# A change to a kernel

A Trainium2 kernel in raw Bass. Each change is traced through the code before it is run; then its result is given, and at the end why.

## The inputs

From the reference program:

~~~python
D_MODEL = 1024
BATCH = 1
SEQ = 512
DEPTH = 2
DEC_BATCH = 8
DEC_SEQ = 8
PAST_LEN = 512
PAGE_SIZE = 128
N_MIXERS = 2
N_NSA_LAYERS = (DEPTH + 1) // 2
N_GDN_LAYERS = DEPTH // 2
NSA_HEAD_DIM = 64
NSA_HEADS = D_MODEL // NSA_HEAD_DIM
NSA_KV_GROUPS = 4
NSA_Q_WIDTH = NSA_HEADS * NSA_HEAD_DIM
NSA_KV_WIDTH = NSA_KV_GROUPS * NSA_HEAD_DIM
NSA_N_KV = 6
NSA_CACHED = 4
NSA_IN = NSA_Q_WIDTH + NSA_N_KV * NSA_KV_WIDTH + 3 * NSA_HEADS
CMP_BLOCK = 32
CMP_STRIDE = 16
SEL_BLOCK = 64
SEL_TOP_N = 8
WINDOW = 512
NSA_Q_BLOCK = 64
FORCE_BONUS = 1e4
REL_BUCKETS = 32
REL_MAX_DIST = 128
GDN_HEAD_K = 128
GDN_HEAD_V = 128
GDN_QK_HEADS = D_MODEL // GDN_HEAD_K
GDN_V_HEADS = 2 * GDN_QK_HEADS
GDN_QK_W = GDN_QK_HEADS * GDN_HEAD_K
GDN_V_W = GDN_V_HEADS * GDN_HEAD_V
GDN_CONV = 4
GDN_CONV_CH = 2 * GDN_QK_W + GDN_V_W
GDN_IN = GDN_CONV_CH + GDN_V_W + 2 * GDN_V_HEADS
GDN_CHUNK = 64
FFN_HIDDEN = 4 * D_MODEL
RMS_EPS = 1e-6
NEG_INF = -1e30
~~~

The reference program's inputs, by name, type and shape:

~~~text
x_prompt: float32 [1, 512, 1024]
x_sample: float32 [8, 8, 1024]
cache_kv: float32 [1, 40, 128, 4, 4, 64]
cache_win: float32 [1, 8, 512, 2, 4, 64]
state_ssm: float32 [1, 8, 16, 128, 128]
state_conv: float32 [1, 8, 3, 4096]
page_table: int32 [8, 4]
rel_bias: float32 [32, 16]
norm_mix: float32 [2, 1024]
norm_ffn: float32 [2, 1024]
norm_final: float32 [1024]
nsa_w_in: float32 [1, 1024, 2608]
nsa_w_out: float32 [1, 1024, 1024]
nsa_cmp_w1: float32 [1, 2, 32, 64, 64]
nsa_cmp_w2: float32 [1, 2, 64, 64]
nsa_cmp_pe: float32 [1, 2, 32, 64]
gdn_w_in: float32 [1, 1024, 6176]
gdn_conv_w: float32 [1, 4, 4096]
gdn_a_log: float32 [1, 16]
gdn_dt_bias: float32 [1, 16]
gdn_norm_w: float32 [1, 128]
gdn_w_out: float32 [1, 2048, 1024]
ffn_w1: float32 [2, 1024, 4096]
ffn_w2: float32 [2, 4096, 1024]
~~~

## The kernel

This version passes the check below. Parts that the changes do not touch are left out, as marked.

~~~python
from contextlib import ExitStack
import numpy as np
import concourse.bass as bass
from concourse import mybir
F32 = mybir.dt.float32
I32 = mybir.dt.int32
ALU = mybir.AluOpType
ACT = mybir.ActivationFunctionType
AX = mybir.AxisListType.X
D = 1024
KD = D // 128
TP = 512
NSEQ, TD = 8, 8
TS = NSEQ * TD
T = TP + TS
PT = TP // 128
H, G, DH = 16, 4, 64
PAST, PAGE = 512, 128
NPG = PAST // PAGE
NC = 31
CB, CST = 32, 16
# ... lines 22 to 27 stand in the diff
SLOTS = 4
HT = T // 2
LREV = PAST + TD + 127
DMAX = PAST + TD - 1
NEAR = 383
ROW = 540
def constants():
# ... lines 35 to 54 left out
    out["cmp_mask"] = (q >= e).astype(np.float32).reshape(128, PT * NC)
    r = np.arange(128)
    out["group_sum"] = ((r[:, None] // 32 == r[None, :] // 32) & (r[:, None] % 8 == r[None, :] % 8)).astype(np.float32)
    out["win_mask"] = np.where(np.arange(8)[None, :] <= (r % 8)[:, None], NEG, 0).astype(np.float32)
# ... lines 59 to 64 left out
    dist = DMAX - np.arange(LREV)
# ... lines 66 to 68 left out
    oh = np.zeros((128, LREV), np.float32)
    oh[bucket, np.arange(LREV)] += 1
# ... lines 71 to 75 left out
CONST = constants()
# ... lines 77 to 86 left out
def release_semaphores(S, keep=()):
# ... lines 88 to 90 left out
    S.nc.all_engine_barrier(sem_only=True)
    S.held = kept
def keep_busy(S, times, bank, at=0):
# ... lines 94 to 113 left out
        self.S, self.kslots = S, kslots
# ... lines 115 to 120 left out
def dense_prefetch(sp, S, nxt, prev=None):
# ... lines 122 to 151 left out
def dense_products(pe, S, d, moving, between=None):
# ... lines 153 to 203 left out
def dense_chunks(eng, S, d, emit, after=None, ready=None):
# ... lines 205 to 235 left out
def norm_scalar(act, S, n, arrived=None):
# ... lines 237 to 245 left out
        for half in range(2):
# ... lines 247 to 249 left out
def norm_vector(dve, S, n, between=None):
# ... lines 251 to 261 left out
class Setup:
    def __init__(self, S, sb):
        self.table, self.line = sb("table", [64, 16]), sb("line", [16, LREV])
# ... lines 265 to 268 left out
        self.line_mm, self.line_sb = S.sem("line_mm"), S.sem("line_sb")
        self.line_out, self.bias_in = S.sem("line_out"), S.sem("bias_in")
        S.pages_in = S.sem("pages_in")
# ... lines 272 to 277 left out
def setup_loads(sp, S, u):
# ... lines 279 to 287 left out
    sp.dma_start(S.cst[:], S.dram["cst"]).then_inc(u.const_in, 16)
    sp.dma_start(S.gatew[:], S.dram["gate_w"]).then_inc(u.const_in, 16)
def setup_near_out(sp, S, u, first, count):
    near = S.near_dram[0:1, :]
    sp.wait_ge(u.line_sb, 2)
# ... lines 293 to 300 left out
def setup_bias_back(sp, S, u):
    sp.wait_ge(u.line_out, 96)
    near, rows = S.near_dram[0:1, :], S.rows_dram[0:1, :]
    sp.dma_start(S.toep[:], bass.AP(near.tensor, 127, [[NEAR - 1, 128], [128 * NEAR, H], [1, 256]])).then_inc(u.bias_in, 16)
    sp.dma_start(S.rowb[:], bass.AP(rows.tensor, TD - 1, [[ROW, 128], [1, PAST + TD]])).then_inc(u.bias_in, 16)
def setup_scalar(act, S, u, sq):
# ... lines 307 to 314 left out
    for k in range(KD):
        act.wait_ge(u.x_in[k], 16)
        if k % 2:
            S.nc.scalar.activation(S.xn[:, k], S.x[:, k], ACT.Copy, scale=S.normw[:, k:k + 1]).then_inc(u.weighted_odd, 1)
# ... lines 319 to 321 left out
def setup_gpsimd(pool, S, u, sq):
# ... lines 323 to 325 left out
    g.memset(u.table[BUCKETS:BUCKETS + 1, :], NEG).then_inc(u.table_set, 1)
# ... lines 327 to 334 left out
def setup_tensor(pe, S, u, sq):
# ... lines 336 to 339 left out
    nc.tensor.matmul(S.ps[0:16, 5, 0:LREV - 512], u.table[:], u.line_sel[:, 512:LREV], start=True,
# ... lines 341 to 345 left out
        for half in range(2):
            mm = nc.tensor.matmul(S.pairs[:, 3, half, :], S.ones[:], sq[:, k, half * HT:half * HT + HT], start=k == 0, stop=k > 0)
    mm.then_inc(u.summed, 1)
def setup_vector(dve, S, u, sq, sums):
# ... lines 350 to 357 left out
    for k in range(0, KD, 2):
        dve.wait_ge(u.x_in[k], 16)
        v.tensor_scalar(S.xn[:, k], S.x[:, k], S.normw[:, k:k + 1], None, ALU.mult).then_inc(u.weighted, 1)
        if k == KD - 2:
            for j in range(high + 1, KD):
# ... lines 363 to 370 stand in the diff
    sums(1)
    dve.wait_ge(u.root, 1)
    v.reciprocal(S.rstd[:, 1], S.rstd[:, 0]).then_inc(u.rstd, 1)
    dve.wait_ge(u.rstd, 1)
def nsa_in_stage(S):
    nc = S.nc
    NS = NSEQ + 1
    STR = PAST // CST
# ... lines 379 to 381 left out
    sem = S.sem
# ... lines 383 to 393 left out
    with ExitStack() as ctx:
        sb = lambda name, shape: ctx.enter_context(nc.sbuf_tensor(name, shape, F32))
# ... lines 396 to 399 left out
        bias = sb("cmp_bias", [128, 2])
# ... lines 401 to 408 left out
        toep = S.toep[:].rearrange("p h t -> p (h t)")
        wsum = toep[:, 0:3072].rearrange("p (b s c) -> p b s c", b=2, s=3)
        p1, p5, p6 = (toep[:, 3072 + HT * k:3072 + HT * k + HT] for k in range(3))
# ... lines 412 to 428 left out
        raw = [raw_a[:], S.x[:].rearrange("p k t -> p (k t)"), raw_b[:], raw_a[:]]
# ... lines 430 to 443 left out
        def _(sp):
# ... lines 445 to 447 left out
            sp.dma_start(S.x_dram[:], raw[1]).then_inc(x_out, 16)
# ... lines 449 to 508 left out
        def _(pe):
# ... lines 510 to 514 left out
            for n in range(1, NB):
                base = 4 * (n % 2)
                pe.wait_ge(d.loaded[n % SLOTS], 16 * (n // SLOTS + 1))
                for p in PRODUCTS:
                    if n == 1 and p == 1:
                        pe.wait_ge(setup.line_sb, 2)
# ... lines 521 to 609 left out
        def _(act):
# ... lines 611 to 642 left out
            def silu(u):
# ... lines 644 to 647 left out
                a_.activation(hid[:].rearrange("p (n c) -> p n c", c=NC),
                              total[:, 0:NS * STR].rearrange("p (n c) -> p n c", c=STR)[:, :, 0:NC], ACT.Silu,
                              bias=bias[:, u // 2:u // 2 + 1]).then_inc(silu_done, 1)
# ... lines 651 to 664 left out
        def _(dve):
            v = nc.vector
            def sum_weights(n):
# ... lines 668 to 672 left out
                v.tensor_tensor(quad[:, slot, 2], quad[:, slot, 0], quad[:, slot, 2], ALU.subtract).then_inc(w_summed, 1)
                dve.wait_ge(w_summed, 4 * n - 3)
                v.tensor_tensor(wsum[:, s2, 1], wsum[:, s2, 0], quad[:, slot, 0], ALU.subtract).then_inc(w_summed, 1)
                dve.wait_ge(w_summed, 4 * n - 1)
                v.tensor_tensor(wsum[:, s2, 2], quad[:, slot, 1], wsum[:, s2, 1], ALU.subtract).then_inc(w_summed, 1)
            def sums(part):
                if part == 0:
                    dve.wait_ge(setup.weighted, KD // 2)
                    dve.wait_ge(setup.weighted_odd, KD // 2)
                    v.tensor_tensor(x_sum[:, 0], xq[:, :, 1], xq[:, :, 0], ALU.subtract).then_inc(sum_set, 1)
                    dve.wait_ge(sum_set, 1)
                    v.tensor_tensor(x_sum[:, 1], xq[:, :, 3], x_sum[:, 0], ALU.subtract).then_inc(sum_set, 1)
                    sum_weights(1)
                else:
                    v.tensor_tensor(x_sum[:, 2], xq[:, :, 3], xq[:, :, 1], ALU.subtract).then_inc(sum_set, 1)
                    dve.wait_ge(sum_set, 2)
                    v.tensor_tensor(x_sum[:, 3], xq[:, :, 2], x_sum[:, 1], ALU.subtract).then_inc(sum_set, 1)
            setup_vector(dve, S, setup, sq, sums)
            def project(c):
                out = chunk(S.qkv, c)
                raw = out
# ... lines 694 to 700 stand in the diff
                a, b, c, e = (S.ps[:, 4 * (n % 2) + k, 0:HT] for k in range(4))
                after = lambda p: dve.wait_ge(d.product, 7 * (n - 1) + STEP[p])
                dve.wait_ge(p1_read, n)
                dve.wait_ge(p6_read, n)
# ... lines 705 to 753 left out
            for u in range(4):
# ... lines 755 to 757 left out
                for g in range(2):
# ... lines 759 to 763 left out
                    if u in (0, 2):
                        at = NS * STR
                        v.tensor_tensor(bias[h, u // 2:u // 2 + 1], S.ps[h, g, at:at + 1], shifted[h, at:at + 1], ALU.add
# ... lines 767 to 777 left out
def prompt_attention_stage(S):
    nc = S.nc
    NJ = PT * 4
    with ExitStack() as ctx:
        sb = lambda name, shape: ctx.enter_context(nc.sbuf_tensor(name, shape, F32))
        vtok = sb("vtok", [128, 2, PT, 256])
        BLOCKS = PT * (PT + 1) // 2
        flat_ring = S.ring[:].rearrange("p s c -> p (s c)")
# ... lines 786 to 791 stand in the diff
        cneg = sb("cneg", [128, PT * NC])
        csc = sb("csc", [128, PT, 2, 40])
        cprob = sb("cprob", [128, PT, 2, NC])
        cmax, csum, cfac = sb("cmax", [128, PT, 2]), sb("csum", [128, PT, 2]), sb("cfac", [128, PT, 2])
# ... lines 796 to 802 stand in the diff
        cmp_read, cstep, cexp, cready = sem("pa_cmp_read"), sem("pa_cstep"), sem("pa_cexp"), sem("pa_cready")
        cpv, o_done, o_out = sem("pa_cpv"), sem("pa_o_done"), sem("pa_o_out")
        S.keys_in, S.rows_in, S.blocks_in = ([sem(f"da_{k}_in{b}") for b in range(KV_BUFFERS)] for k in ("keys", "rows", "blocks"))
        block = ctx.enter_context(nc.Block(no_gpsimd_drain=True))
# ... lines 807 to 817 left out
        for job in range(NJ):
# ... lines 819 to 836 left out
        def score_bank(k, half):
            return SB2 + 2 * (k % 2) + half
        def unit(job, i, half):
            return (job * PT + i) * 2 + half + 1
# ... lines 841 to 847 left out
        def _(pool):
            nc.gpsimd.memset(csc[:], 0.0).then_inc(consts, 1)
            for job in range(NJ):
                pool.wait_ge(fac_set, job + 1)
                for half in range(2):
                    for i in range(PT - 1):
                        p = prob[job % 3][half][:, p_at(i):p_at(i) + width(i)]
                        nc.gpsimd.tensor_scalar(p, p, fac[:, job % 2, half, i:i + 1], None, ALU.mult).then_inc(scaled, 1)
        @block.tensor
        def _(pe):
# ... lines 858 to 865 left out
            def bank_free(k, half):
# ... lines 867 to 871 left out
                else:
                    pe.wait_ge(exped, unit(was[0], was[1], half))
            def qk(job, i):
                m, pair, _, br = heads(job)
                for half in range(2):
# ... lines 877 to 879 left out
                    nc.tensor.matmul(S.ps[:, score_bank(k, half), 0:width(i)], S.qkv[p, m, 128 * i:128 * i + 128],
                                     S.qkv[p, 12 + 4 * br + pair, 0:width(i)], start=True, stop=True).then_inc(score, 1)
            def cmp_scores(m):
                k = slot["cmp", m]
                for half in range(2):
# ... lines 885 to 890 left out
                    mm.then_inc(score, 1)
# ... lines 892 to 912 left out
            def times_v(job, j):
                m, pair, _, br = heads(job)
                for half in range(2):
                    pe.wait_ge(turned_out, chunk_no[job, half, min(j, 2)] + 1)
                    if br == 0 and j == 0 and m >= 2:
                        pe.wait_ge(o_out, m - 1)
                    mm = nc.tensor.matmul(S.ps[64 * half:64 * half + 64, OB + m % 2, 128 * j:TP],
                                          vtok[:, br, j, pair * 128 + 64 * half:][:, 0:64],
                                          turnedp[:, job % 2, half, pt_at(j):pt_at(j) + 128 * (PT - j)],
                                          start=br == 0 and j == 0, stop=br == 1 and j == PT - 1)
# ... lines 923 to 949 left out
        def _(act):
# ... lines 951 to 954 left out
            def exp(job, i):
                k = slot[job, i]
                for half in range(2):
                    act.wait_ge(maxed, unit(job, i, half))
                    if i == 0 and job >= 3:
                        act.wait_ge(turned, chunk_no[job - 3, half, 2] + 1)
                    if i == 0 and half == 0 and job >= 2:
# ... lines 962 to 968 stand in the diff
                to = pt_at(g)
                for half in range(2):
                    n = chunk_no[job, half, g]
                    act.wait_ge(turned, n + 1)
                    if job >= 2:
                        act.wait_ge(pv, job - 1)
                    nc.scalar.activation(turnedp[:, job % 2, half, to:to + cols], S.ps[:, TB + n % 2, 0:cols],
# ... lines 976 to 982 stand in the diff
                    act.wait_ge(turned, n + 1)
                    if m >= 1:
                        act.wait_ge(cpv, m)
# ... lines 986 to 993 left out
                        turned_copy(step - 2, s)
                if step % 2 == 1 and step < NJ:
                    cmp_turned(step // 2)
# ... lines 997 to 1003 stand in the diff
            neg3 = cneg[:].rearrange("p (i c) -> p i c", c=NC)
            def bias_max(job, i):
                m, pair, h0, br = heads(job)
# ... lines 1007 to 1022 stand in the diff
                c0 = m * 8
                sc = csc[:, :, :, 9:40]
                for half in range(2):
                    dve.wait_ge(score, 2 * k + half + 1)
                    if half == 0 and m >= 1:
                        dve.wait_ge(cready, m)
                    v.tensor_tensor(csc[:, :, half, 9:40], S.ps[:, score_bank(k, half), 0:128]
                                    .rearrange("p (i c) -> p i c", i=PT)[:, :, 0:NC], neg3, ALU.add).then_inc(cmp_read, 1)
                dve.wait_ge(cmp_read, 2 * m + 2)
                dve.sem_inc(cstep, 2)
                for half in range(2):
                    near = bass.AP(csc, half * 40, [[PT * 2 * 40, 128], [88, PT], [1, 16]])
# ... lines 1035 to 1041 stand in the diff
            def cmp_normal(m):
                _, pair, h0, _ = heads(2 * m)
                c0 = m * 8
                sc = csc[:, :, :, 9:40]
                dve.wait_ge(cexp, m + 1)
                v.tensor_tensor(sc, sc, mask4, ALU.mult).then_inc(cstep, 1)
                dve.wait_ge(cstep, c0 + 7)
                v.tensor_reduce(csum[:], sc, AX, ALU.add).then_inc(cstep, 1)
                dve.wait_ge(cstep, c0 + 8)
# ... lines 1051 to 1054 left out
                g = S.gates[:, 0:PT, :].rearrange("p i (h b) -> p i h b", b=3)[:, :, h0:h0 + 5:4, 0]
# ... lines 1056 to 1059 left out
                v.tensor_tensor(cprob[:], sc, cfac[:].unsqueeze(3).broadcast_to([128, PT, 2, NC]),
                                ALU.mult).then_inc(cready, 1)
            def factors(job):
                m, pair, h0, br = heads(job)
                f0 = m * 7 + 3 + 2 * br
                dve.wait_ge(exped, unit(job, PT - 1, 1))
# ... lines 1066 to 1069 left out
                g = S.gates[:, 0:PT, :].rearrange("p i (h b) -> p h i b", b=3)[:, h0:h0 + 5:4, :, 1 + br]
# ... lines 1071 to 1073 left out
                for half in range(2):
                    p = prob[job % 3][half][:, p_at(PT - 1):p_at(PT - 1) + width(PT - 1)]
# ... lines 1076 to 1093 left out
def kv_view(S, buffer):
    tile = (S.x[:].rearrange("p k t -> p (k t)")[:, 0:4096], S.ring[:, 2:4].rearrange("p s c -> p (s c)"),
            S.ring[:, 0:2].rearrange("p s c -> p (s c)"), S.toep[:].rearrange("p h d -> p (h d)"))[buffer]
# ... lines 1097 to 1109 left out
def decode_attention_stage(S):
    nc = S.nc
    WINDOWS = [(0, 1), (1, 1), (0, 0), (1, 0)] + [(n, br) for n in range(2, NSEQ) for br in (1, 0)]
    NW = len(WINDOWS)
    last = {n: max(w for w in range(NW) if WINDOWS[w][0] == n) for n in range(NSEQ)}
    with ExitStack() as ctx:
        sb = lambda name, shape: ctx.enter_context(nc.sbuf_tensor(name, shape, F32))
        sem = S.sem
        qc = sb("da_q", [128, NSEQ, 2, 32])
        vnew = sb("vnew", [TS, 2, 256])
        rowb_win = sb("rowb_win", [128, PAST])
# ... lines 1121 to 1126 stand in the diff
        imp1, imp, hit = sb("imp1", [128, NSEQ, 8]), sb("imp", [128, NSEQ, 8]), sb("hit", [128, NSEQ, 8])
        oc = sb("oc", [128, NSEQ, DH])
        sc = [sb(f"dsc{b}", [128, PAST + TS]) for b in range(3)]
        pt, ptn = sb("dpt", [128, 2, PAST]), sb("dptn", [TS, 2, 128])
        nmax, rsum, fac = sb("dnmax", [128, 2]), sb("drsum", [128, 3, 2]), sb("dfac", [128, 2])
        o1, o2 = sb("do1", [128, DH]), sb("do2", [128, 2, DH])
        A, TB, TN, OB, XB = 0, 2, 4, 5, 7
        vec, q_set, newb_set, news_set = sem("da_vec"), sem("da_q_set"), sem("da_newb_set"), sem("da_news_set")
# ... lines 1135 to 1142 stand in the diff
        block = ctx.enter_context(nc.Block(no_gpsimd_drain=True))
        out_d = S.dense["nsa_out"]
        @block.sync
        def _(sp):
# ... lines 1147 to 1158 left out
        @block.gpsimd
        def _(pool):
            g = nc.gpsimd
            for pair in range(2):
# ... lines 1163 to 1169 stand in the diff
            pool.wait_ge(news_set, 2)
            def new_scores(w):
                n, br = WINDOWS[w]
                if w >= 3:
                    pool.wait_ge(turned, w - 2)
                g.tensor_copy(sc[w % 3][:, PAST:PAST + TS], news[:, n, br, :]).then_inc(tail, 1)
            def selection(n):
                if n >= 2:
                    pool.wait_ge(cached, WINDOWS.index((n - 2, 0)) + 1)
                g.tensor_tensor(rowb_sel[:, n % 2, :].rearrange("p (b t) -> p b t", t=64),
                                S.rowb[:, 0:PAST].rearrange("p (b t) -> p b t", t=64),
                                hit[:, n, :].unsqueeze(2).broadcast_to([128, NBLK, 64]), ALU.add).then_inc(sel_set, 1)
# ... lines 1182 to 1191 left out
        def _(pe):
            rows = lambda g: slice(32 * g, 32 * g + 32)
            groups = [(g // 2, slice(64 * (g % 2), 64 * (g % 2) + 64), rows(g)) for g in range(4)]
            for br in range(2):
                for pr in range(2):
                    mm = nc.tensor.transpose(S.ps[0:TS, XB, (2 * br + pr) * 128:][:, 0:128],
                                             S.qkv[:, 14 + 4 * br + pr, TP:T], S.c("ident"))
            mm.then_inc(vn_mm, 1)
            keep_busy(S, 1, A)
# ... lines 1201 to 1212 left out
            def qk(w):
                n, br = WINDOWS[w]
                win_keys, _, pages = kv_view(S, n % KV_BUFFERS)
                if br:
# ... lines 1217 to 1219 left out
                if w >= 2:
                    pe.wait_ge(cached, w - 1)
                for pair, p, r in groups:
                    keys = win_keys[p, pair, :] if br else pages[p, :, 128 * pair:128 * pair + 128]
                    mm = nc.tensor.matmul(S.ps[r, A + w % 2, :], qc[p, n, pair, :], keys, start=True, stop=True)
                mm.then_inc(score, 1)
            def turn(w):
                pe.wait_ge(prob, w + 1)
# ... lines 1228 to 1232 left out
                nc.tensor.transpose(S.ps[0:TS, TN, 0:128], sc[w % 3][:, PAST:PAST + TS], S.c("ident")).then_inc(turned, 1)
            def times_v(w):
                n, br = WINDOWS[w]
# ... lines 1236 to 1240 left out
                if n >= 2:
                    pe.wait_ge(comb, n - 1)
                for j in range(NPG):
                    for g in range(4):
                        nc.tensor.matmul(S.ps[rows(g), OB + n % 2, 64 * br:64 * br + 64], pt[:, w % 2, 128 * j + 32 * g:128 * j + 32 * g + 32],
                                         vals[:, j, 64 * g:64 * g + 64], start=j == 0, stop=False, skip_group_check=True)
                for g in range(4):
                    mm = nc.tensor.matmul(S.ps[rows(g), OB + n % 2, 64 * br:64 * br + 64], ptn[:, w % 2, 32 * g:32 * g + 32],
                                          vnew[:, br, 64 * g:64 * g + 64], start=False, stop=True, skip_group_check=True)
                mm.then_inc(pv, 1)
            def turn_out(n):
                pe.wait_ge(comb, n + 1)
# ... lines 1253 to 1256 left out
            keep_busy(S, 3, A + 1)
            qk(1)
            pe.wait_ge(normal, 1)
            for n in range(NSEQ):
                mm = nc.tensor.transpose(S.ps[0:NC, TB + n // 4, 128 * (n % 4):128 * (n % 4) + 128], csc[:, n, :],
# ... lines 1262 to 1277 left out
            pe.wait_ge(news_set, 2)
# ... lines 1279 to 1289 left out
            keep_busy(S, 1, TB)
        @block.scalar
        def _(act):
            a_ = nc.scalar
# ... lines 1294 to 1306 stand in the diff
                if w >= 2:
                    act.wait_ge(pv, w - 1)
                a_.activation(pt[:, w % 2, :], S.ps[:, TB + w % 2, :], ACT.Copy).then_inc(turned_out, 1)
# ... lines 1310 to 1332 left out
        def _(dve):
            v = nc.vector
            ops = [0]
            def then(i):
                ops[0] += 1
                i.then_inc(vec, 1)
                dve.wait_ge(vec, ops[0])
            def scores(w):
                n, br = WINDOWS[w]
                s_ = sc[w % 3]
                dve.wait_ge(score, w + 1)
                if w >= 3:
# ... lines 1345 to 1360 stand in the diff
                dve.wait_ge(comb_step, 3 * n + 2)
                v.scalar_tensor_tensor(out=o1[:], in0=bank[:, 0:64], scalar=fac[:, 0:1], in1=oc[:, n, :],
                                       op0=ALU.mult, op1=ALU.add).then_inc(comb_step, 1)
# ... lines 1364 to 1366 left out
                v.scalar_tensor_tensor(out=o2[:], in0=bank[:, 64:128].unsqueeze(1).broadcast_to([128, 2, DH]), scalar=fac[:, 1:2],
                                       in1=o1[:].unsqueeze(1).broadcast_to([128, 2, DH]), op0=ALU.mult, op1=ALU.add
                                       ).then_inc(comb, 1)
            rowc = S.rowb[:, CB - 1:PAST:CST].unsqueeze(1).broadcast_to([128, NSEQ, NC])
            per_n = lambda k, m: cst[:, k, :].unsqueeze(2).broadcast_to([128, NSEQ, m])
# ... lines 1372 to 1381 stand in the diff
            for h in range(2):
                dve.wait_ge(new_mm, h + 1)
                v.tensor_tensor(news[:, 4 * h:4 * h + 4], S.ps[:, OB + h, :].rearrange("p (n b t) -> p n b t", n=4, b=2),
                                newb[:, 4 * h:4 * h + 4].unsqueeze(2).broadcast_to([128, 4, 2, TS]), ALU.add).then_inc(news_set, 1)
            dve.wait_ge(cexp, 1)
            then(v.tensor_reduce(cst[:, 1, :], csc[:], AX, ALU.add))
# ... lines 1388 to 1393 stand in the diff
            then(v.tensor_copy(imp1[:], S.ps[:, TN, 0:64].rearrange("p (n b) -> p n b", b=8)))
            dve.sem_inc(imp_copied, 1)
            dve.wait_ge(oc_mm, 1)
            then(v.tensor_tensor(oc[:], S.ps[:, XB, :].rearrange("p (n c) -> p n c", n=NSEQ),
                                 S.gate_rows[:].rearrange("p (n b) -> p n b", b=3)[:, :, 0:1].broadcast_to([128, NSEQ, DH]), ALU.mult))
            dve.wait_ge(imp_mm, 2)
            then(v.tensor_copy(imp[:], S.ps[:, TN, 256:320].rearrange("p (n b) -> p n b", b=8)))
            dve.sem_inc(imp_copied, 1)
            then(v.tensor_reduce(cst[:, 0, :], imp[:, :, mid], AX, ALU.min))
            then(v.tensor_tensor(hit[:, :, mid], imp[:, :, mid], per_n(0, 6), ALU.is_equal))
# ... lines 1404 to 1410 stand in the diff
                    scores(w)
                for n in range(NSEQ):
                    if last[n] + 3 == w:
# ... lines 1414 to 1469 left out
        sem = lambda name: S.sem(f"final_{name}")
# ... lines 1471 to 1477 left out
def final_squares(act, S, f, pair, done):
    act.wait_ge(*done)
    for k in (2 * pair, 2 * pair + 1):
        S.nc.scalar.activation(f.sq[k], S.x[:, k], ACT.Square).then_inc(f.squared, 1)
        S.nc.scalar.activation(S.xn[:, k], S.x[:, k], ACT.Copy, scale=final_weight(S, k)).then_inc(f.weighted, 1)
# ... lines 1483 to 1490 left out
def final_scalar(act, S, f, c21, c12):
    a_ = S.nc.scalar
# ... lines 1493 to 1495 left out
    a_.activation(S.xn[:, 7], S.x[:, 7], ACT.Copy, scale=final_weight(S, 7)).then_inc(f.weighted, 1)
    a_.activation(S.xn[:, 6, 0:HT], S.x[:, 6, 0:HT], ACT.Copy, scale=final_weight(S, 6)).then_inc(f.weighted, 1)
    act.wait_ge(c12, 24)
    a_.activation(f.sq[6][:, HT:T], S.x[:, 6, HT:T], ACT.Square).then_inc(f.squared, 1)
    a_.activation(S.xn[:, 6, HT:T], S.x[:, 6, HT:T], ACT.Copy, scale=final_weight(S, 6)).then_inc(f.weighted, 1)
# ... lines 1501 to 1522 left out
        for half in range(2):
# ... lines 1524 to 1561 left out
def mlp_stage(S, layer, index, nxt, block, prev, xn_free):
    nc = S.nc
    d = S.dense[f"mlp{layer}"]
    sem = lambda name: S.sem(f"mlp{layer}_{name}")
# ... lines 1566 to 1572 left out
    with ExitStack() as ctx:
        sb = lambda name, shape: ctx.enter_context(nc.sbuf_tensor(f"{name}{layer}", shape, F32))
# ... lines 1575 to 1588 left out
        tail = len(blocks) - 4
# ... lines 1590 to 1677 left out
        def _(act):
            act.wait_ge(*xn_free)
            for k in range(1, KD, 2):
                prev.chunk_added(act, k)
                nc.scalar.activation(S.xn[:, k], S.x[:, k], ACT.Copy,
                                     scale=S.normw[:, index * KD + k:index * KD + k + 1]).then_inc(weighted_odd, 1)
# ... lines 1684 to 1708 left out
        def _(pool):
            g = nc.gpsimd
            def sum_weights(unit):
# ... lines 1712 to 1714 left out
                g.tensor_tensor(quad[:, slot, 2], quad[:, slot, 0], quad[:, slot, 2], ALU.subtract).then_inc(w_summed, 1)
                pool.wait_ge(w_summed, 4 * unit + 1)
                g.tensor_tensor(wsum[:, slot, 1], wsum[:, slot, 0], quad[:, slot, 0], ALU.subtract).then_inc(w_summed, 1)
                pool.wait_ge(w_summed, 4 * unit + 3)
                g.tensor_tensor(wsum[:, slot, 2], quad[:, slot, 1], wsum[:, slot, 1], ALU.subtract).then_inc(w_summed, 1)
# ... lines 1720 to 1752 left out
        def _(dve):
# ... lines 1754 to 1761 left out
            v.tensor_tensor(x_sum[:, 0], xq[:, :, 1], xq[:, :, 0], ALU.subtract).then_inc(x_summed, 1)
            dve.wait_ge(weighted_odd, 4)
            dve.wait_ge(x_summed, 1)
            v.tensor_tensor(x_sum[:, 1], xq[:, :, 3], x_sum[:, 0], ALU.subtract).then_inc(x_summed, 1)
            v.tensor_tensor(xq[:, :, 1], xq[:, :, 3], xq[:, :, 1], ALU.subtract).then_inc(x_summed, 1)
            dve.wait_ge(x_summed, 2)
            v.tensor_tensor(x_sum[:, 2], xq[:, :, 2], x_sum[:, 1], ALU.subtract).then_inc(x_summed, 1)
# ... lines 1769 to 1774 left out
            def hidden_sums(i):
                pair = i % 8
                dve.wait_ge(hidden, 5 * i + 1)
                v.tensor_tensor(hid_sum[:, 0, pair], hid[:, pair, 1], hid[:, pair, 0], ALU.subtract).then_inc(hidden, 1)
                v.tensor_tensor(hid[:, pair, 1], hid[:, pair, 3], hid[:, pair, 1], ALU.subtract).then_inc(hidden, 1)
                dve.wait_ge(hidden, 5 * i + 2)
                v.tensor_tensor(hid_sum[:, 1, pair], hid[:, pair, 3], hid_sum[:, 0, pair], ALU.subtract).then_inc(hidden, 1)
                dve.wait_ge(hidden, 5 * i + 4)
                v.tensor_tensor(hid_sum[:, 2, pair], hid[:, pair, 2], hid_sum[:, 1, pair], ALU.subtract).then_inc(hidden, 1)
# ... lines 1784 to 1839 left out
def add_seven_stage(S, name, pairs, q, nxt, room=None, back=None, block=None):
    nc = S.nc
    d = S.dense[name]
    sem = lambda k: S.sem(f"{name}_{k}")
# ... lines 1844 to 1846 left out
    with ExitStack() as ctx:
        sb = lambda k, shape: ctx.enter_context(nc.sbuf_tensor(f"{name}_{k}", shape, F32))
# ... lines 1849 to 1924 left out
        def _(pool):
            g = nc.gpsimd
            def sum_weights(n):
# ... lines 1928 to 1936 left out
                for s in slots:
                    g.tensor_tensor(wsum[:, s, 1], wsum[:, s, 0], quad[:, s, 0], ALU.subtract).then_inc(w_summed, 1)
                for s in slots:
                    g.tensor_tensor(quad[:, s, 2], quad[:, s, 0], quad[:, s, 2], ALU.subtract).then_inc(w_summed, 1)
                pool.wait_ge(w_summed, at + 2 * per)
                for s in slots:
                    g.tensor_tensor(wsum[:, s, 2], quad[:, s, 1], wsum[:, s, 1], ALU.subtract).then_inc(w_summed, 1)
# ... lines 1944 to 1957 left out
        def _(dve):
            v = nc.vector
            v.tensor_tensor(by_pair[0], q[:, :, :, 1], q[:, :, :, 0], ALU.subtract).then_inc(summed, 1)
            dve.wait_ge(summed, 1)
            v.tensor_tensor(by_pair[1], q[:, :, :, 3], by_pair[0], ALU.subtract).then_inc(summed, 1)
            v.tensor_tensor(q[:, :, :, 1], q[:, :, :, 3], q[:, :, :, 1], ALU.subtract).then_inc(summed, 1)
            dve.wait_ge(summed, 2)
            v.tensor_tensor(by_pair[2], q[:, :, :, 2], by_pair[1], ALU.subtract).then_inc(summed, 1)
# ... lines 1966 to 1993 left out
def gdn_in_stage(S):
# ... lines 1995 to 1997 left out
    sem = lambda name: S.sem(f"gi_{name}")
# ... lines 1999 to 2006 left out
    with ExitStack() as ctx:
        sb = lambda name, shape: ctx.enter_context(nc.sbuf_tensor(f"gi_{name}", shape, F32))
# ... lines 2009 to 2035 left out
        square, sum_mm, unit_root, unit_rstd, unit = (sem(k) for k in ("square", "sum_mm", "unit_root", "unit_rstd", "unit"))
# ... lines 2037 to 2212 left out
        def _(act):
            a_ = nc.scalar
            for k in range(1, KD, 2):
                a_.activation(S.xn[:, k], S.x[:, k], ACT.Copy, scale=S.normw[:, 2 * KD + k:2 * KD + k + 1]).then_inc(weighted_odd, 1)
            for k in range(KD):
                a_.activation(sq[:, k], S.x[:, k], ACT.Square).then_inc(squared, 1)
            def first_tap(n, m):
# ... lines 2220 to 2226 left out
                a_.activation(cv[:, m, 0:CV], pre[:, 2 * (n % 2) + m, 0:CV], ACT.Copy,
                              scale=convw[:, 4 * h:4 * h + 1]).then_inc(tap0, 1)
# ... lines 2229 to 2247 left out
            def unit_roots(e):
# ... lines 2249 to 2251 left out
                for half, k in enumerate(sum_banks(e)):
                    a_.activation(root_of(e)[:, half * HT:half * HT + HT], S.ps[:, k, 0:HT], ACT.Sqrt,
                                  bias=S.eps[:]).then_inc(unit_root, 1)
            for n in range(NB + 4):
                base = 4 * (n % 2)
                if n == 1:
                    act.wait_ge(mean_mm, 1)
                    for half in range(2):
                        a_.activation(root_tile[:, half * HT:half * HT + HT], S.ps[:, base + 1 + 2 * half, 0:HT], ACT.Sqrt,
                                      scale=1.0 / D, bias=S.eps[:]).then_inc(root, 1)
# ... lines 2262 to 2268 left out
                if n == SUMS + 1:
                    act.wait_ge(cumsum_mm, 1)
                    for at, dst in ((0, S.upto), (80, S.rest)):
                        a_.activation(dst[:, 0:PT, :], S.ps[:, base + 1, HT + at:HT + at + 64].rearrange("p (i h) -> p i h", h=GV),
                                      ACT.Exp).then_inc(lut, 1)
                        a_.activation(dst[0:TS, PT, :], S.ps[0:TS, base + 1, HT + at + 64:HT + at + 80], ACT.Exp).then_inc(lut, 1)
                    a_.activation(S.pairw[:], S.gdec[:], ACT.Exp).then_inc(decay_set, 1)
                    a_.activation(S.total[:], S.ps[:, base + 3, HT:HT + 64].rearrange("p (i h) -> p i h", h=GV),
                                  ACT.Exp).then_inc(lut, 1)
                    a_.activation(S.total_seq[:], S.ps[:, base + 3, HT + 64:HT + 192].rearrange("p (n h) -> p n h", h=GV),
                                  ACT.Exp).then_inc(lut, 1)
# ... lines 2280 to 2291 left out
                if n == 3:
                    act.wait_ge(gate, 5)
                    a_.activation(w1[:], w1[:], ACT.Exp).then_inc(lut, 1)
                    a_.activation(params[:, 0, :], params[:, 0, :], ACT.Exp).then_inc(lut, 1)
# ... lines 2296 to 2318 left out
        def _(pool):
            g = nc.gpsimd
            g.memset(ab[:], 0.0).then_inc(zeroed, 1)
            def sum_weights(n):
# ... lines 2323 to 2327 left out
                g.tensor_tensor(quad[:, slot, 2], quad[:, slot, 0], quad[:, slot, 2], ALU.subtract).then_inc(w_summed, 1)
                pool.wait_ge(w_summed, 4 * n + 1)
                g.tensor_tensor(wsum[:, s2, 1], wsum[:, s2, 0], quad[:, slot, 0], ALU.subtract).then_inc(w_summed, 1)
                pool.wait_ge(w_summed, 4 * n + 3)
                g.tensor_tensor(wsum[:, s2, 2], quad[:, slot, 1], wsum[:, s2, 1], ALU.subtract).then_inc(w_summed, 1)
# ... lines 2333 to 2383 left out
        def _(dve):
# ... lines 2385 to 2388 left out
            v.tensor_tensor(x_sum[0], xq[:, :, 1], xq[:, :, 0], ALU.subtract).then_inc(x_summed, 1)
            dve.wait_ge(weighted_odd, 4)
            dve.wait_ge(x_summed, 1)
            v.tensor_tensor(x_sum[1], xq[:, :, 3], x_sum[0], ALU.subtract).then_inc(x_summed, 1)
            v.tensor_tensor(x_sum[2], xq[:, :, 3], xq[:, :, 1], ALU.subtract).then_inc(x_summed, 1)
            dve.wait_ge(x_summed, 2)
            v.tensor_tensor(x_sum[3], xq[:, :, 2], x_sum[1], ALU.subtract).then_inc(x_summed, 1)
# ... lines 2396 to 2434 left out
            def then(i):
                gates[0] += 1
                i.then_inc(gate, 1)
                dve.wait_ge(gate, gates[0])
# ... lines 2439 to 2529 left out
        self.sem = {e: S.sem(f"{name}_{e}") for e in steps}
# ... lines 2531 to 2544 left out
def wait_step(eng, c, e, job, step=None):
# ... lines 2546 to 2558 left out
def gdn_stage(S):
    nc = S.nc
    zd, out_d = S.dense["gdn_z"], S.dense["gdn_out"]
    with ExitStack() as ctx:
        sb = lambda name, shape: ctx.enter_context(nc.sbuf_tensor(name, shape, F32))
        sem = S.sem
# ... lines 2565 to 2586 left out
        S.seq_stored = (seq_out, 64)
# ... lines 2588 to 2975 left out
        def _(act):
# ... lines 2977 to 3028 left out
            def out(n, b, nj, hg, pr):
# ... lines 3030 to 3032 left out
                done(a_.activation(S.gq[:, 8 * h + 4:8 * h + 8, 128 * i:128 * i + w],
                                   S.ps[:, 4 * b + 1, 0:4 * w].rearrange("p (j t) -> p j t", j=4), ACT.Copy,
                                   scale=S.gnormw[:, 0:1]), n, "act")
# ... lines 3036 to 3045 left out
            for hg in range(4):
                for pr in range(3):
                    tail = norms_before(hg, pr)
# ... lines 3049 to 3084 left out
        def _(dve):
# ... lines 3086 to 3184 left out
            for hg in range(4):
                for pr in range(3):
                    tail = [norm_sum(n, b, nj) for n, _, b, nj in norms_before(hg, pr)]
# ... lines 3188 to 3246 left out
def build(nc, dram, out):
    S = Tiles()
    S.nc, S.dram, S.out = nc, dram, out
    with ExitStack() as ctx:
        S.held = []
        S.sem = lambda name: new_semaphore(S, name)
        sb = lambda name, shape, dt=F32: ctx.enter_context(nc.sbuf_tensor(name, shape, dt))
        S.ps = ctx.enter_context(nc.psum_tensor("ps", [128, 8, 512], F32))
        S.pairs = S.ps[:].rearrange("p (a b) c -> p a b c", b=2)[:, :, :, 0:HT]
        S.x = sb("x", [128, KD, T])
        S.xn = sb("xn", [128, KD, T])
        S.ring = sb("ring", [128, SLOTS, 8 * 256])
        S.rstd = sb("rstd", [128, 2, T])
        S.ones = sb("ones", [128, 128])
        S.eps = sb("eps", [128, 1])
        S.cst = sb("cst", [128, dram["cst"].shape[1]])
        S.c = lambda name: S.cst[:, CCOL[name][0]:CCOL[name][1]]
        S.normw = sb("normw", [128, 5 * KD])
        S.near_dram = nc.dram_tensor("near_scratch", [H * 128, NEAR], F32)
        S.rows_dram = nc.dram_tensor("rows_scratch", [H * TD, ROW + 1], F32)
        S.gate_dram = nc.dram_tensor("gate_scratch", [TS, 3 * H], F32)
        S.x_dram = nc.dram_tensor("x_scratch", [128, KD * T], F32)
        S.dense = DenseStages(S, {"nsa_in": 1, "gdn_z": 1})
# ... lines 3270 to 3322 left out
def inputs_on_device(v):
    a = {}
    a["x"] = feature(np.concatenate([v["x_prompt"].reshape(TP, D), v["x_sample"].reshape(TS, D)]))
    cst = dict(CONST)
# ... lines 3327 to 3418 left out
~~~

## The check

Each version is built for the chip and then run in the instruction-level simulator with its race detector on. The run must end, and the outputs must be finite and agree with the reference within bounds. A version can fail by a data race, a semaphore race, a deadlock, NaN or inf, wrong values, a read of memory that it has not written, or a refusal by the build. The simulator fills memory that was never written with NaN and refuses most reads of bytes that still belong to an earlier tile. The race detector takes semaphore waits and drains, with what follows from them, as order. Queue order serves between TensorE's matmuls and transposes, except in the row-tile case below; on another engine it does not order a compute instruction's write after an earlier compute instruction's read, whatever the distance. It also counts as data races, when nothing orders them, two engines on one PSUM bank and 32-partition quadrant, reads included; two matmuls from different row tiles of one tiling mode into one bank and quadrant; and two Pool instructions in which different Q7 cores both read or both write the same 16 partitions, the cores being counted from each operand's start partition. A wait on an engine's compute instruction covers its earlier compute instructions. Most reads of SBUF or PSUM bytes last written under another tensor's name are refused, padding included.

## Change 1, to the kernel above

~~~diff
--- before.py
+++ after.py
@@ -22,6 +22,7 @@
 NBLK = PAST // 64
 BUCKETS = 32
 NEG = -1e30
+BIG = 3e38
 EPS = 1e-6
 FF = 4 * D
 GH, GV = 8, 16
@@ -363,8 +364,8 @@
                 add_square(j)
     sums(0)
     dve.wait_ge(u.line_mm, 1)
-    v.tensor_copy(u.line[:, 0:512], S.ps[0:16, 4, :]).then_inc(u.line_sb, 1)
-    v.tensor_copy(u.line[:, 512:LREV], S.ps[0:16, 5, 0:LREV - 512]).then_inc(u.line_sb, 1)
+    v.tensor_scalar(u.line[:, 0:512], S.ps[0:16, 4, :], -1.0, None, ALU.mult).then_inc(u.line_sb, 1)
+    v.tensor_scalar(u.line[:, 512:LREV], S.ps[0:16, 5, 0:LREV - 512], -1.0, None, ALU.mult).then_inc(u.line_sb, 1)
     dve.wait_ge(u.summed, 1)
     v.tensor_scalar(S.rstd[:, 1].rearrange("p (h t) -> p h t", h=2), S.pairs[:, 3], 1.0 / D, EPS, ALU.mult, ALU.add
                     ).then_inc(u.mean, 1)
@@ -694,7 +695,7 @@
                 if c < 2:
                     dve.wait_ge(first_mm, c + 1)
                     raw = S.pairs[:, c]
-                v.scalar_tensor_tensor(out=out, in0=raw, scalar=DH ** -0.5 if c < 8 else 1.0,
+                v.scalar_tensor_tensor(out=out, in0=raw, scalar=-DH ** -0.5 if c < 8 else 1.0,
                                        in1=S.rstd[:, 1].rearrange("p (h t) -> p h t", h=2), op0=ALU.mult, op1=ALU.mult
                                        ).then_inc(made, 1)
             def combine(n):
@@ -786,6 +787,7 @@
         prob = [[flat_ring[:, (2 * b + half) * 128 * BLOCKS:][:, 0:128 * BLOCKS] for half in range(2)] for b in range(3)]
         turnedp = sb("probt", [128, 2, 2, 128 * BLOCKS])
         nmax = sb("nmax", [128, 4])
+        far = sb("pa_far", [128, 4])
         rsum = sb("rsum", [128, 2, 2, PT])
         rcp = sb("rcp", [128, 2, PT])
         fac = sb("fac", [128, 2, 2, PT])
@@ -796,7 +798,7 @@
         cprobt = sb("cprobt", [NC, 2, TP])
         sem = S.sem
         vt_mm, vt_out, consts, neg_set = sem("pa_vt_mm"), sem("pa_vt_out"), sem("pa_consts"), sem("pa_neg_set")
-        score, biased, maxed, exped = sem("pa_score"), sem("pa_biased"), sem("pa_maxed"), sem("pa_exped")
+        score, far_set, maxed, exped = sem("pa_score"), sem("pa_far_set"), sem("pa_maxed"), sem("pa_exped")
         fac_step, fac_set, scaled = sem("pa_fac_step"), sem("pa_fac_set"), sem("pa_scaled")
         last_scaled = sem("pa_last_scaled")
         turned, turned_out, pv = sem("pa_turned"), sem("pa_turned_out"), sem("pa_pv")
@@ -962,7 +964,7 @@
                         act.wait_ge(fac_set, job - 1)
                     nc.scalar.activation(prob[job % 3][half][:, p_at(i):p_at(i) + width(i)],
                                          S.ps[:, score_bank(k, half), 0:width(i)], ACT.Exp,
-                                         bias=nmax[:, 2 * (i % 2) + half:2 * (i % 2) + half + 1],
+                                         bias=nmax[:, 2 * (i % 2) + half:2 * (i % 2) + half + 1], scale=-1.0,
                                          accum_out=rsum[:, job % 2, half, i:i + 1]).then_inc(exped, 1)
             def turned_copy(job, g):
                 cols = 128 * len(blocks_of(g))
@@ -976,7 +978,7 @@
                                          ACT.Copy).then_inc(turned_out, 1)
             def cmp_exp(m):
                 act.wait_ge(cstep, m * 8 + 6)
-                nc.scalar.activation(csc[:, :, :, 9:40], csc[:, :, :, 9:40], ACT.Exp).then_inc(cexp, 1)
+                nc.scalar.activation(csc[:, :, :, 9:40], csc[:, :, :, 9:40], ACT.Exp, scale=-1.0).then_inc(cexp, 1)
             def cmp_turned(m):
                 for half in range(2):
                     n = chunk_no["cmp", m, half]
@@ -997,7 +999,7 @@
         @block.vector
         def _(dve):
             v = nc.vector
-            v.tensor_scalar(cneg[:], S.c("cmp_mask"), -NEG, NEG, ALU.mult, ALU.add).then_inc(neg_set, 1)
+            v.tensor_scalar(cneg[:], S.c("cmp_mask"), NEG, -NEG, ALU.mult, ALU.add).then_inc(neg_set, 1)
             dve.wait_ge(neg_set, 1)
             dve.wait_ge(consts, 1)
             mask4 = S.c("cmp_mask").rearrange("p (i c) -> p i c", c=NC).unsqueeze(2).broadcast_to([128, PT, 2, NC])
@@ -1007,16 +1009,21 @@
                 k = slot[job, i]
                 n = width(i)
                 w = min(n, 256)
+                if n > w:
+                    f = 2 * (i % 2)
+                    dve.wait_ge(score, 2 * k + 2)
+                    v.tensor_reduce(far[:, f:f + 2], S.ps[:, score_bank(k, 0):score_bank(k, 0) + 2, 0:n - w], AX, ALU.min
+                                    ).then_inc(far_set, 1)
+                    dve.wait_ge(far_set, 2 * job + i - 1)
                 for half in range(2):
+                    b = 2 * (i % 2) + half
                     dve.wait_ge(score, 2 * k + half + 1)
-                    tail = S.ps[:, score_bank(k, half), n - w:n]
-                    v.tensor_tensor(tail, tail, S.toep[:, h0 + 4 * half, 256 - w:256], ALU.add).then_inc(biased, 1)
-                for half in range(2):
-                    dve.wait_ge(biased, unit(job, i, half))
                     if unit(job, i, half) > 4:
                         dve.wait_ge(exped, unit(job, i, half) - 4)
-                    v.tensor_reduce(nmax[:, 2 * (i % 2) + half:2 * (i % 2) + half + 1],
-                                    S.ps[:, score_bank(k, half), 0:n], AX, ALU.max, negate=True).then_inc(maxed, 1)
+                    near = S.ps[:, score_bank(k, half), n - w:n]
+                    v.tensor_tensor_reduce(near, near, S.toep[:, h0 + 4 * half, 256 - w:256], 1.0,
+                                           far[:, b:b + 1] if n > w else BIG, ALU.add, ALU.min, nmax[:, b:b + 1]
+                                           ).then_inc(maxed, 1)
             def cmp_softmax(m):
                 _, pair, h0, _ = heads(2 * m)
                 k = slot["cmp", m]
@@ -1035,7 +1042,7 @@
                     tb = S.toep[:, h0 + 4 * half:h0 + 4 * half + 1, 15:256:16].broadcast_to([128, PT, 16])
                     v.tensor_tensor(near, near, tb, ALU.add).then_inc(cstep, 1)
                 dve.wait_ge(cstep, c0 + 4)
-                v.tensor_reduce(cmax[:], sc, AX, ALU.max).then_inc(cstep, 1)
+                v.tensor_reduce(cmax[:], sc, AX, ALU.min).then_inc(cstep, 1)
                 dve.wait_ge(cstep, c0 + 5)
                 v.tensor_tensor(sc, sc, cmax[:].unsqueeze(3).broadcast_to([128, PT, 2, NC]),
                                 ALU.subtract).then_inc(cstep, 1)
@@ -1121,6 +1128,7 @@
         rowb_sel = sb("rowb_sel", [128, 2, PAST])
         newb = sb("newb", [128, NSEQ, TS])
         news = sb("da_news", [128, NSEQ, 2, TS])
+        tailmin = sb("da_tailmin", [128, NSEQ, 2])
         csc = sb("dcsc", [128, NSEQ, NC])
         cst = sb("dcst", [128, 3, NSEQ])
         cprobt = sb("dcprobt", [NC, NSEQ, 128])
@@ -1135,8 +1143,8 @@
         vn_mm, vn_out, cs_mm, new_mm = sem("da_vn_mm"), sem("da_vn_out"), sem("da_cs_mm"), sem("da_new_mm")
         centered, cexp, normal, ct_mm, ct_out = (sem(f"da_{k}") for k in ("centered", "cexp", "normal", "ct_mm", "ct_out"))
         imp_mm, imp_copied, hit_set, oc_mm = (sem(f"da_{k}") for k in ("imp_mm", "imp_copied", "hit_set", "oc_mm"))
-        score, tail, sel_set, cached, maxed, prob = (
-            sem(f"da_{k}") for k in ("score", "tail", "sel_set", "cached", "maxed", "prob"))
+        score, tail, sel_set, cached, prob = (
+            sem(f"da_{k}") for k in ("score", "tail", "sel_set", "cached", "prob"))
         turned, turned_out, pv = sem("da_turned"), sem("da_turned_out"), sem("da_pv")
         comb, comb_step, o_turned, o_out = sem("da_comb"), sem("da_comb_step"), sem("da_o_turned"), sem("da_o_out")
         x_back = sem("da_x_back")
@@ -1163,7 +1171,7 @@
                 for hp in range(4):
                     g.tensor_copy(qc[:, :, pair, 8 * hp:8 * hp + 8],
                                   S.qkv[:, 4 * pair + hp, TP:T].rearrange("p (n t) -> p n t", t=TD)).then_inc(q_set, 1)
-            g.memset(newb[:], NEG).then_inc(newb_set, 1)
+            g.memset(newb[:], -NEG).then_inc(newb_set, 1)
             pool.wait_ge(newb_set, 1)
             for n in range(NSEQ):
                 g.tensor_copy(newb[:, n, 8 * n:8 * n + 8], S.rowb[:, PAST:PAST + TD]).then_inc(newb_set, 1)
@@ -1294,13 +1302,14 @@
             act.wait_ge(vn_mm, 1)
             a_.activation(vnew[:].rearrange("p r c -> p (r c)"), S.ps[0:TS, XB, :], ACT.Copy).then_inc(vn_out, 1)
             act.wait_ge(centered, 1)
-            a_.activation(csc[:], csc[:], ACT.Exp).then_inc(cexp, 1)
+            a_.activation(csc[:], csc[:], ACT.Exp, scale=-1.0).then_inc(cexp, 1)
             def exp(w):
                 n, br = WINDOWS[w]
-                act.wait_ge(maxed, w + 1)
+                act.wait_ge(cached, w + 1)
+                act.wait_ge(tail, w + 1)
                 if n >= 3:
                     act.wait_ge(comb, n - 2)
-                a_.activation(sc[w % 3][:], sc[w % 3][:], ACT.Exp, bias=nmax[:, w % 2:w % 2 + 1],
+                a_.activation(sc[w % 3][:], sc[w % 3][:], ACT.Exp, bias=nmax[:, w % 2:w % 2 + 1], scale=-1.0,
                               accum_out=rsum[:, n % 3, br:br + 1]).then_inc(prob, 1)
             def copies(w):
                 act.wait_ge(turned, w + 1)
@@ -1345,16 +1354,15 @@
                     dve.wait_ge(turned, w - 2)
                 if br == 0:
                     dve.wait_ge(sel_set, n + 1)
-                v.tensor_tensor(s_[:, 0:PAST], S.ps[:, A + w % 2, :], rowb_win[:] if br else rowb_sel[:, n % 2, :],
-                                ALU.add).then_inc(cached, 1)
-                dve.wait_ge(cached, w + 1)
-                dve.wait_ge(tail, w + 1)
                 if w >= 2:
                     dve.wait_ge(prob, w - 1)
-                v.tensor_reduce(nmax[:, w % 2:w % 2 + 1], s_[:], AX, ALU.max, negate=True).then_inc(maxed, 1)
+                v.tensor_tensor_reduce(s_[:, 0:PAST], S.ps[:, A + w % 2, :], rowb_win[:] if br else rowb_sel[:, n % 2, :], 1.0,
+                                       tailmin[:, n, br:br + 1], ALU.add, ALU.min, nmax[:, w % 2:w % 2 + 1]).then_inc(cached, 1)
             def combine(n):
                 bank = S.ps[:, OB + n % 2, :]
                 dve.wait_ge(pv, last[n] + 1)
+                if n:
+                    dve.wait_ge(comb, n)
                 v.reciprocal(fac[:], rsum[:, n % 3, :]).then_inc(comb_step, 1)
                 dve.wait_ge(comb_step, 3 * n + 1)
                 v.tensor_tensor(fac[:], fac[:], S.gate_rows[:, 3 * n + 1:3 * n + 3], ALU.mult).then_inc(comb_step, 1)
@@ -1372,10 +1380,10 @@
             blk = S.c("blk_no").unsqueeze(1).broadcast_to([128, NSEQ, 8])
             mid = slice(1, 7)
             then(v.tensor_copy(rowb_win[:], S.rowb[:, 0:PAST]))
-            then(v.tensor_tensor(rowb_win[:, 0:8], rowb_win[:, 0:8], S.c("win_mask"), ALU.add))
+            then(v.tensor_tensor(rowb_win[:, 0:8], rowb_win[:, 0:8], S.c("win_mask"), ALU.subtract))
             dve.wait_ge(cs_mm, 1)
             then(v.tensor_tensor(csc[:], S.ps[:, TN, 0:256].rearrange("p (n c) -> p n c", n=NSEQ)[:, :, 0:NC], rowc, ALU.add))
-            then(v.tensor_reduce(cst[:, 0, :], csc[:], AX, ALU.max))
+            then(v.tensor_reduce(cst[:, 0, :], csc[:], AX, ALU.min))
             then(v.tensor_tensor(csc[:], csc[:], per_n(0, NC), ALU.subtract))
             dve.sem_inc(centered, 1)
             dve.wait_ge(newb_set, 1 + NSEQ)
@@ -1388,6 +1396,8 @@
             then(v.reciprocal(cst[:, 2, :], cst[:, 1, :]))
             then(v.tensor_tensor(csc[:], csc[:], per_n(2, NC), ALU.mult))
             dve.sem_inc(normal, 1)
+            dve.wait_ge(news_set, 2)
+            then(v.tensor_reduce(tailmin[:], news[:], AX, ALU.min))
             scores(0)
             scores(1)
             dve.wait_ge(imp_mm, 1)
@@ -1404,7 +1414,7 @@
             then(v.tensor_tensor(hit[:, :, mid], hit[:, :, mid], blk[:, :, mid], ALU.mult))
             then(v.tensor_reduce(cst[:, 1, :], hit[:, :, mid], AX, ALU.max))
             then(v.tensor_tensor(hit[:], blk, per_n(1, 8), ALU.is_equal))
-            then(v.tensor_scalar(hit[:], hit[:], NEG, None, ALU.mult))
+            then(v.tensor_scalar(hit[:], hit[:], -NEG, None, ALU.mult))
             dve.sem_inc(hit_set, 1)
             for w in range(2, NW + 4):
                 if w < NW:
~~~

### Trace

1. The diff, in order.
   - `BIG = 3e38` is added.
   - `u.line` is copied from banks 4 and 5 with a factor -1.0.
   - The q chunks (`c < 8`) get the scale `-DH ** -0.5`.
   - `far` [128, 4] is added, and `biased` becomes `far_set`.
   - Both prompt `Exp` calls get `scale=-1.0`, and `cneg` changes sign.
   - `bias_max` becomes a far reduce plus `tensor_tensor_reduce`, and `cmax` takes a minimum.
   - Decode gains `tailmin` [128, 8, 2] and drops `maxed`. `newb`, the window mask and `hit` change sign, and the exps get `scale=-1.0`.
   - `scores` fuses its add and its reduce, `combine` gains a wait on `comb`, and `tailmin` is reduced before `scores(0)`.

2. Does every score term change sign? `q` carries the minus for the prompt (`S.qkv[p, m, ...]`) and for decode (`qc` copies `S.qkv[:, ..., TP:T]`). The biases `toep` and `rowb` come from `u.line` through DRAM, so they are negated, and the `NEG` entries become +1e30. With s' = -s, the minimum of s' is -max s. The bias `nmax` equalled -max before through `negate=True` and equals min s' now. The Trainium skill's ScalarE page gives `func(scale * in + bias)`, so the result is exp(s - max). Masked entries give exp of about -1e30, which is 0.

3. Compressed branch of the prompt. `cneg` is mask·(-1e30) + 1e30, so 0 where visible and 1e30 where masked. The near bias is added, the minimum subtracted, and Exp applied with scale -1. A fully masked row yields finite values of at most 1, and `mask4` zeroes them as before. Columns 0 to 8 of `csc` come from the memset and stay outside `sc`.

4. Signs in decode. `newb` is 1e30 apart from its copied rows of negated `rowb`. `win_mask` holds -1e30, and `ALU.subtract` makes that +1e30. `hit` becomes +1e30 for the excluded block. `csc` adds the negated `rowc`, subtracts its minimum, and Exp has scale -1. The block importance is computed from the normalised probabilities, so the sign no longer enters. All terms agree.

5. Counts on `far_set`. The mask layout gives `width(i)` = 128(i+1), so `n > w` holds for i = 2 and 3 only. Job 0: i=2 waits for 2·0+2-1 = 1 and i=3 for 2. Job 1: 3 and 4. Last job, 15: 31 and 32. Two increments per job match. The units already had to run in ascending order, since `maxed` is compared with `unit`.

6. Can a far write overtake the earlier read of that slot? At (job, 2) columns 0:2 are rewritten. The preceding unit (job, 1, half 1) has number 8·job+4 and waited for `exped` 8·job. ACT reached that value after `maxed` 8·job, which covers every `tensor_tensor_reduce` of job-1, its reads of `far` included. For (job, 3) the same earlier wait serves. In the first job the slots are fresh. The read after write inside a unit is closed by the `far_set` wait.

7. Is `nmax` still safe? Slot b = 2(i%2)+half recurs after four units, and `exped` at `unit - 4` is now waited before the fused instruction. Unit 5 waits for 1, unit 128 for 124. ACT has then read the old bias.

8. Banks. The far reduce reads banks `score_bank(k,0)` and the next one after `score` 2k+2, so both matmuls have landed. ACT touches bank half 0 only after `maxed` for half 0, and by then DVE works on half 1, another bank. The PE refill waits for `exped`, which follows both DVE accesses. The fused instruction has one PSUM tensor input and `toep` from SBUF, and writes fp32 in place, which the Trainium skill's PSUM page allows. The far columns 0:n-w and the near columns n-w:n are disjoint.

9. What went with the `biased` waits? They also ordered older DVE work. Within `cmp_*`, `cready`, `cstep` and `cmp_read` order the printed reuse. For `factors`, successive calls lie about eight units apart, and a wait for `exped` four units back reaches DVE work after the previous call. Parts of `factors` and the step loop are left out, so the end of that sequence cannot be walked fully.

10. Decode `scores`. At w=0 and 1, `tailmin` was completed by `then`, and `news` by `news_set` 2. At w=2, `prob` 1 frees `nmax[:, 0]`; at w=15, `prob` 14 frees slot 1. `sc[w % 3]` is freed by `turned` w-2. DVE no longer touches the tail columns, so its lost wait on `tail` matters only to ACT, and `exp` now waits for both `cached` w+1 and `tail` w+1. PE and Pool still use `cached`, which fires once the fused instruction has read the bank and `rowb_sel`.

11. What did the removed `cached` and `tail` waits cover on DVE? The `cached` wait ordered `fac` between successive `combine` calls that have a `scores` call between them. The new line `dve.wait_ge(comb, n)` covers this: call n=1 waits for 1, n=7 for 7, with one increment per call on the last reader of `fac` and `o1`. DVE itself made those increments earlier, so no cycle forms. `rsum` is rewritten only after ACT's `comb` wait.

12. Operands of `tensor_tensor_reduce`. The [128, 1] start values `far` and `tailmin` are fp32, `BIG` is a finite fp32 value below the maximum, and the accumulator columns are [128, 1]. The order is out, in0, in1, scale, start, two ops, accumulator; the Trainium skill does not say how the builder takes it. New space is 16 and 64 bytes per partition before padding. Two semaphores change: one renamed, one removed.

13. Weighing. No fault was found. The riskiest new access is the fused write of `nmax` with its start value from `far`, closed by `dve.wait_ge(far_set, 2 * job + i - 1)` and `dve.wait_ge(exped, unit(job, i, half) - 4)`. Remaining doubt lies in the left-out part of `factors` and in the operand form of the new instruction. The forecast is a pass.

Verdict before the run: it passes the check (chance of passing: 79 in 100).

### Result

The version passed the check. It also gave the right result on a Trainium2 chip.

## Why change 1 passed

A near version failed with a data race:

~~~text
RaceCondition: Single-core race (core 0)
WRITE(dfac) without proper synchronization with prior op READ(dfac) which is DVE instruction #643, but this WRITE is only synchronized with DVE instructions through #642.
[cut]
~~~

From that version to this one:

~~~diff
--- before.py
+++ after.py
@@ -1362,4 +1362,6 @@
                 bank = S.ps[:, OB + n % 2, :]
                 dve.wait_ge(pv, last[n] + 1)
+                if n:
+                    dve.wait_ge(comb, n)
                 v.reciprocal(fac[:], rsum[:, n % 3, :]).then_inc(comb_step, 1)
                 dve.wait_ge(comb_step, 3 * n + 1)
~~~

The place most easily broken is `fac` between successive `combine` calls. The first instruction of a call, `v.reciprocal(fac[:], ...)`, writes `fac`; the last of the previous call, the `scalar_tensor_tensor` into `o2`, reads `fac[:, 1:2]` and increments `comb`.

In the earlier passing kernel `scores` held `dve.wait_ge(cached, w + 1)`. That waited on DVE's own newest instruction, so it also covered an earlier `combine`. The fused `tensor_tensor_reduce` no longer needs that wait, and the order goes with it.

By the printed loop `combine(0)` runs at w=5 and `combine(1)` at w=6. Between them `scores(6)` waits for `prob` 5, which reaches DVE only through window 4. `combine(1)` waits for `pv` 4, which also reaches only window 4. Neither covers the `o2` instruction. The new `dve.wait_ge(comb, n)`, here 1, does.

The near version lacks only that line. Its message says the write of `dfac` is synchronized through #642 while the read is #643. This is likely the reciprocal of `combine(1)` against the last read in `combine(0)`; the message names no call. The deciding rule, from the check, is that DVE queue order does not order a write after an earlier read. Whether the near version would go wrong on a chip is not run.

The trace in hindsight. The forecast was right. Step 11 decided it: it found that the removed `cached` wait had ordered `fac`, and that `dve.wait_ge(comb, n)` replaces it, 1 for n=1 up to 7 for n=7. The recounts hold: `far_set` 1 and 2 in job 0, 31 and 32 in job 15; `exped` 124 for unit 128; `prob` 1 at w=2 and 14 at w=15. 

Step 13 ranked the `far` and `nmax` accesses as riskiest, whereas the near version broke at `fac`. Step 9 rested partly on left-out lines of `factors`, and step 12 left open the operand form of `tensor_tensor_reduce`. The pass settles both for the simulator, and the right result on the chip shows the new instruction works there.

To carry over. When fusing two VectorE instructions removes a wait on the engine's own semaphore, list every earlier VectorE read that this wait also covered, such as a small buffer rewritten by the next call of a helper, and find the wait that now orders each rewrite.
